# A change to a kernel

A Trainium2 kernel in raw Bass. Each change is traced through the code before it is run; then its result is given, and at the end why.

## The inputs

From the reference program:

~~~python
D_MODEL = 1024
BATCH = 1
SEQ = 512
DEPTH = 1
CHUNK = 64
Q_BLOCK = 128
NORM_EPS = 1e-6
MLA_HEADS = 8
MLA_Q_RANK = 384
MLA_KV_RANK = 256
MLA_NOPE = 64
MLA_ROPE = 32
MLA_QK_DIM = MLA_NOPE + MLA_ROPE
MLA_V = 64
ROPE_THETA = 10000.0
FOX_HEADS = 8
FOX_HEAD_DIM = 64
FOX_WIDTH = FOX_HEADS * FOX_HEAD_DIM
SSM_HEADS = 16
SSM_HEAD_DIM = 64
SSM_INNER = SSM_HEADS * SSM_HEAD_DIM
SSM_GROUPS = 2
SSM_STATE = 128
SSM_CONV = 4
SSM_XBC = SSM_INNER + 2 * SSM_GROUPS * SSM_STATE
D_FF = 2816
FFN_CONV = 3
N_BRANCH = 3
MLA_OUT = MLA_HEADS * MLA_V
MLA_IN = MLA_Q_RANK + MLA_KV_RANK + MLA_ROPE
FOX_IN = 3 * FOX_WIDTH + FOX_HEADS
SSM_IN = SSM_INNER + SSM_XBC + SSM_HEADS
GATE_IN = N_BRANCH * D_MODEL
D_IN = MLA_IN + FOX_IN + SSM_IN + GATE_IN
PLE_DIM = 256
BRANCH_WIDTH = D_MODEL // 2
N_BRANCH_2 = 4
SG_BLOCK = 128
SG_GROUPS = 4
SG_WIDTH = BRANCH_WIDTH
GLA_HEADS = 4
GLA_DK = 64
GLA_DV = BRANCH_WIDTH // GLA_HEADS
GLA_RANK = 16
GLA_TAU = 16.0
ATT_HEADS = 8
ATT_BAND = 9
def setup_inputs(seed=0):
    out = dict(first_inputs(seed))
    for name, value in second_inputs(seed + 1).items():
        if name != "x":
            out[name + "_2"] = value
    return out
def setup_inputs(seed=0):
    import zlib
    import numpy as np
    out = dict(_drawn_inputs(seed))
    spreads = {}
    factors = {'norm_mix_g': 3.041,
     'b_gate': 8.0,
     'mla_q_norm_g': 8.0,
     'mla_kv_norm_g': 8.0,
     'mla_q_gain': 8.0,
     'mla_k_gain': 8.0,
     'fox_q_gain': 8.0,
     'fox_k_gain': 8.0,
     'ssm_conv_b': 22.78,
     'ssm_D': 180.979,
     'ssm_norm_g': 20.242,
     'norm_ffn_g': 3.566,
     'ffn_conv_b': 7.219,
     'sg_ln_g_2': 42.073,
     'sg_ln_b_2': 172.765,
     'gla_b_a_2': 5.881,
     'gla_norm_g_2': 37.459,
     'conv_dw_b_2': 19.132,
     'conv_ln_g_2': 145.233,
     'conv_ln_b_2': 200.0,
     'b_gate_2': 29.6,
     'norm3_g_2': 200.0,
     'b_ple_gate_2': 200.0,
     'norm1_g_2': 2.783,
     'sg_b_2': 29.363,
     'gla_w_a2_2': 3.502,
     'att_rel_bias_2': 24.466,
     'norm2_g_2': 8.0,
     'p_2': 8.0,
     'w_ple_gate_2': 8.0,
     'w_ple_2': 8.0}
    for name, (base, spread) in spreads.items():
        noise = np.random.default_rng([zlib.crc32(name.encode()), seed]).standard_normal(out[name].shape)
        drawn = base * np.exp(spread * noise) if base else spread * noise
        out[name] = __import__('jax').numpy.asarray(drawn.astype(out[name].dtype))
    for name, factor in factors.items():
        out[name] = (out[name] * factor).astype(out[name].dtype)
    return out
~~~

## The kernel

This version passes the check below. Parts that the changes do not touch are left out, as marked.

~~~python
from contextlib import ExitStack
import numpy as np
import concourse.bass as bass
from concourse import mybir
F32 = mybir.dt.float32
F32R = mybir.dt.float32r
I32 = mybir.dt.int32
ALU = mybir.AluOpType
ACT = mybir.ActivationFunctionType
AX = mybir.AxisListType.X
P = 128
EPS = 1e-6
# ... lines 13 to 17 left out
def build(nc, A, out):
    S, DM = A["x"].shape[1:]
    NT = S // P
    KT = DM // P
    ROPE = 32
    NOPE = 64
    DQ = NOPE + ROPE
    HEADS = 8
    HD = 64
    SH = A["ssm_D"].shape[1]
    QR = A["mla_w_uq"].shape[1]
    KVR = A["mla_w_ukv"].shape[1]
    DFF = A["ffn_w_down"].shape[1]
    FT = DFF // P
    FA = FT // 2 + 1
    RING = 3
# ... lines 34 to 39 stand in the diff
            return ctx.enter_context(nc.sbuf_tensor(name, shape, dt))
# ... lines 41 to 46 stand in the diff
        with ExitStack() as again:
            WL = again.enter_context(nc.sbuf_tensor("WL", [P, RING, SLAB], F32R))
        W = sb("W", [P, RING, SLAB])
# ... lines 50 to 54 left out
        ident = sb("ident", [P, P])
        ones = sb("ones", [P, P])
        mask = sb("mask", [P, S])
        tri = sb("tri", [P, P])
        stat = sb("stat", [P, 64])
        stat2 = sb("stat2", [P, 64])
# ... lines 61 to 70 left out
        hb = sb("hb", [P, 8])
# ... lines 72 to 77 left out
        def at(off, *shape, area=None):
            n = int(np.prod(shape))
            v = (arena if area is None else area)[:, off:off + n]
            if len(shape) == 1:
                return v
            names = "abcd"[:len(shape)]
            return v.rearrange(f"p ({' '.join(names)}) -> p {' '.join(names)}",
                               **{c: s for c, s in zip(names, shape)})
        def bc(ap, shape):
            return ap.to_broadcast(shape)
        pe_done = sem("pe_done")
# ... lines 89 to 98 left out
        consts = sem("consts")
        rows_zero = sem("rows_zero")
        first_params_in = sem("first_params_in")
# ... lines 102 to 107 stand in the diff
        dve_chain = sem("dve_chain")
        pool_chain = sem("pool_chain")
        var_ready = sem("var_ready")
# ... lines 111 to 116 stand in the diff
        head_squares = sem("head_squares")
        dve_taps = sem("dve_taps")
        pool_taps = sem("pool_taps")
# ... lines 120 to 123 left out
        heads_ready = sem("heads_ready")
        probs_ready = sem("probs_ready")
        soft_ready = sem("soft_ready")
        f_ready = sem("f_ready")
# ... lines 128 to 213 left out
        GLU, CONV = 23040, 6144
        first_params = [p for p in place if p[1] < P]
        slab_of = {}
        def use(eng, name):
            eng.wait_ge(pe_done, R[name] + 1)
            return ps[R[name] % NB]
        def freed(ins, name):
            ins.then_inc(bank_free[R[name] % NB], 1)
        def taken(eng, name):
            eng.wait_ge(bank_free[R[name] % NB], R[name] // NB + 1)
# ... lines 224 to 228 left out
        def _(pe):
            parts = [0]
            def bank(name):
                r = len(R)
                R[name] = r
                slab_of[name] = len(slabs) - 1
                if r >= NB:
                    pe.wait_ge(bank_free[r % NB], r // NB)
                return ps[r % NB]
            def slab(kt, cols, *pieces):
                i = len(slabs)
                slabs.append((kt, cols, pieces))
                release.append(None)
                pe.wait_ge(slab_lo, i + 1)
                return [w[:, i % RING, 0:kt * cols].rearrange("p (k n) -> p k n", k=kt) for w in (WH, WL)]
            def slab_read():
                release[-1] = (pe_done, len(R))
# ... lines 246 to 252 left out
            def gemm_f(name, w, kt, c0, tiles, src, n0=0):
                for c in range(tiles):
                    b = bank((name, n0 + c))
                    for k in range(kt):
                        sl = slice(c0 + c * P, c0 + (c + 1) * P)
                        mm = product(b[:, :], [x[:, k, sl] for x in w], src(k), k == 0, k == kt - 1)
                    mm.then_inc(pe_done, 1)
            def gemm_t(name, w, kt, c0, n, src, half=0):
                for t in range(NT):
                    b = bank((name, t, half))
                    for k in range(kt):
                        mm = product(b[:, 0:n], src(k, t), [x[:, k, c0:c0 + n] for x in w], k == 0, k == kt - 1)
                    mm.then_inc(pe_done, 1)
            def gemm_t_long(name, full, c0, src, half=0, k0=0, kn=None):
                kn = KT if kn is None else kn
                banks = [bank((name, t, half)) for t in range(NT)]
                starts = list(range(kn % 4 - 4 if kn % 4 else 0, kn, 4))
                for ks in starts:
                    kt = ks + 4 - max(ks, 0)
                    ks = max(ks, 0)
                    w = slab(kt, 512, full[:, k0 + ks:k0 + ks + kt, c0:c0 + 512])
                    last_slab = ks + kt == kn
                    for t in range(NT):
                        for k in range(kt):
                            mm = product(banks[t][:, :], src(ks + k, t), [x[:, k, :] for x in w],
                                         ks + k == 0, last_slab and k == kt - 1)
                        if last_slab:
                            mm.then_inc(pe_done, 1)
                    if not last_slab:
                        mm.then_inc(slab_part, 1)
                        parts[0] += 1
                        release[-1] = (slab_part, parts[0])
                for t in range(NT):
                    slab_of[name, t, half] = len(slabs) - 1
                slab_read()
# ... lines 288 to 292 left out
            def hn(k):
                normed(k)
                return HH[:, k, :], HL[:, k, :]
            def hnt(k, t):
# ... lines 297 to 300 left out
            def win(c0, c1, name="w_in"):
                return A[name][0, :, c0:c1].rearrange("(k p) n -> p k n", p=P)
            def norm(tag, n):
                banks = [bank((tag, k)) for k in range(KT)]
                for t in range(NT):
                    pe.wait_ge(xn_ready, NT * n + t + 1)
                    for k in range(KT):
                        tr = pe.transpose(banks[k][:, t * P:(t + 1) * P],
                                          at(XN, NT, DM)[:, t, k * P:(k + 1) * P], ident[:, :])
# ... lines 310 to 316 stand in the diff
                    if s < N:
                        h, t = divmod(s, NT)
                        b = bank((tag, "S", s))
                        n = (t + 1) * P
                        if s == 0:
# ... lines 322 to 327 stand in the diff
                        b = bank((tag, "PT", i))
                        if i == 0:
                            keep_clock(b, KEEP["weights"])
                        pe.wait_ge(probs_ready, base + i + 1)
                        for kb in range(t + 1):
                            tr = pe.transpose(b[:, kb * P:(kb + 1) * P], p[:, i % 4, kb * P:(kb + 1) * P],
                                              ident[:, :])
                        tr.then_inc(pe_done, 1)
                    i = s - LAG_O
                    if 0 <= i < N:
# ... lines 338 to 340 left out
                        for kb in range(t + 1):
                            mm = pe.matmul(b[:, 0:HD], pts[:, i % 3, kb * P:(kb + 1) * P],
                                           v[:, kb, h * HD:(h + 1) * HD], start=(kb == 0), stop=(kb == t))
                        mm.then_inc(pe_done, 1)
                taken(pe, (tag, "O", N - 1))
                for k in range(4):
                    b = bank((tag, "OT", k))
                    for t in range(NT):
                        tr = pe.transpose(b[:, t * P:(t + 1) * P], o[:, t, k * P:(k + 1) * P], ident[:, :])
                    tr.then_inc(pe_done, 1)
            def turn_heads(tag, which, src, d):
                for h in range(HEADS):
                    b = bank((tag, which, h))
                    for t in range(NT):
                        tr = pe.transpose(b[0:d, t * P:(t + 1) * P], src[:, t, h, 0:d], ident[:, :])
                    tr.then_inc(pe_done, 1)
            def pe_init():
                pe.wait_ge(consts, 1)
                pe.wait_ge(first_params_in, 16 * len(first_params))
                pe.transpose(bank(("par", 0))[:, 0:P], rows[:, 0, :], ident[:, :]).then_inc(pe_done, 1)
            def pe_mla():
# ... lines 362 to 369 left out
                for i in range(1, NPAR):
                    b = bank(("par", i))
                    pe.transpose(b[:, 0:P], rows[:, i, :], ident[:, :]).then_inc(pe_done, 1)
                sq = at(15360, 5, S)
                cg = pair(2048, 5)
                taken(pe, ("c", 5))
                b = bank("kr")
                for t in range(NT):
                    tr = pe.transpose(b[:, t * ROPE:(t + 1) * ROPE], at(1024, S)[0:ROPE, t * P:(t + 1) * P],
                                      ident[0:ROPE, 0:ROPE])
# ... lines 380 to 390 stand in the diff
                    gemm_t("uq", w, 3, 0, 384, lambda k, t: [c[:, k, t * P:(t + 1) * P] for c in cg], half)
                    slab_read()
                w = slab(2, HEADS * P, A["mla_w_ukv"][0].rearrange("(k p) n -> p k n", p=P))
# ... lines 394 to 430 stand in the diff
                    w = slab(KT, 256, win(2216 + 256 * q, 2472 + 256 * q))
                    gemm_t("z", w, KT, 0, 256, hnt, q)
                    slab_read()
                def turn_conv(c):
# ... lines 435 to 437 left out
                    for t in range(NT):
                        tr = pe.transpose(b[:, t * P:(t + 1) * P], src[:, t * P:(t + 1) * P], ident[:, :])
                    tr.then_inc(pe_done, 1)
# ... lines 441 to 455 left out
                SS = at(19456, S)
                b = bank("ss")
                pe.wait_ge(ssm_rows, 3)
                for t in range(NT):
                    tr = pe.transpose(b[:, t * P:(t + 1) * P], SS[:, t * P:(t + 1) * P], ident[:, :])
                tr.then_inc(pe_done, 1)
                b = bank("cdec")
                EB = at(22536, NT, P)
                for t in range(NT):
                    mm = pe.matmul(b[:, t * SH:(t + 1) * SH], EB[0:SH, t, :], ident[0:SH, 0:SH],
                                   start=True, stop=True)
                mm.then_inc(pe_done, 1)
# ... lines 468 to 470 left out
                def yturn(t):
                    for half in range(2):
                        b = bank(("yT", t, half))
                        pe.wait_ge(yn_ready, t + 1)
                        for k in range(4):
                            tr = pe.transpose(b[:, k * P:(k + 1) * P],
                                              at(12288, NT, DM)[:, t, (4 * half + k) * P:(4 * half + k + 1) * P],
                                              ident[:, :])
                        tr.then_inc(pe_done, 1)
                for t in range(NT):
# ... lines 481 to 483 left out
                    for g in range(2):
                        mm = pe.matmul(b[:, g * P:(g + 1) * P], BC[:, g, tok], BC[:, 2 + g, tok],
                                       start=True, stop=True)
                    mm.then_inc(pe_done, 1)
                    def arow(q):
# ... lines 489 to 493 left out
                        mm.then_inc(pe_done, 1)
                    arow(0)
                    arow(1)
                    if t > 0:
                        taken(pe, ("up", t - 1, 1))
                        for g in range(2):
                            b = bank(("yo", t, g))
                            pe.matmul(b[:, :], BC[:, 2 + g, tok], St[:, g * 512:(g + 1) * 512],
                                      start=True, stop=True).then_inc(pe_done, 1)
                    if t < NT - 1:
                        for g in range(2):
# ... lines 505 to 508 left out
                            pe.matmul(b[:, :], Bt[:, t, g * P:(g + 1) * P], xw[:, g * 512:(g + 1) * 512],
                                      start=True, stop=True).then_inc(pe_done, 1)
                    pe.wait_ge(xdt_ready, t + 1)
                    for q in range(4):
# ... lines 513 to 520 left out
                        if q % 2 == 1:
                            mm.then_inc(pe_done, 1)
# ... lines 523 to 779 left out
        def _(pool):
            chain = [0]
            def link(ins):
                chain[0] += 1
                ins.then_inc(pool_chain, 1)
                pool.wait_ge(pool_chain, chain[0])
# ... lines 786 to 805 left out
            def pool_ssm():
# ... lines 807 to 809 left out
                TS = at(19968, NT, P)
# ... lines 811 to 816 left out
                for t in range(NT):
# ... lines 818 to 826 left out
                    pool.tensor_tensor(hv(x), hv(x), bc(drow[:, :].unsqueeze(2), HQ), ALU.mult).then_inc(xd_ready, 1)
# ... lines 828 to 851 left out
            def pool_band():
# ... lines 853 to 855 left out
                pool.dma_start(rel_dram, bc(at(18752, 640)[0:HEADS, :].unsqueeze(1), [HEADS, P, 640])).then_inc(rel_out, 16)
# ... lines 857 to 874 left out
        def _(act):
            chain = [0]
            roots = [0]
            made = [0]
            def split(upto):
                while made[0] < min(upto + 1, len(slabs)):
                    j = made[0]
                    n = slabs[j][0] * slabs[j][1]
                    act.wait_ge(slab_in[j % RING], 16 * loaded(j))
                    act.activation(WH[:, j % RING, 0:n], W[:, j % RING, 0:n], ACT.Copy).then_inc(slab_hi, 1)
                    made[0] += 1
            def result(name):
                split(slab_of[name] + 1)
                return use(act, name)
            def link(ins):
                chain[0] += 1
                ins.then_inc(act_chain, 1)
                act.wait_ge(act_chain, chain[0])
            def root(view):
                roots[0] += 1
                act.wait_ge(var_ready, roots[0])
                act.activation(view, view, ACT.Sqrt).then_inc(root_ready, 1)
            def act_init():
                xr = A["x"][0].rearrange("(t p) d -> p t d", p=P)
                for t in range(NT):
                    act.dma_start(X[:, t, :], xr[:, t, :]).then_inc(x_in[t], 16)
                act.wait_ge(rows_zero, 1)
                for ap, start, n in first_params:
                    act.dma_start(rows[start % P:start % P + n, start // P, 0:ap.shape[1]], ap)\
                        .then_inc(first_params_in, 16)
            def square(t):
                act.activation(at(JUNK, NT, DM)[:, t, :], X[:, t, :], ACT.Square, accum_out=stat[:, t:t + 1])\
# ... lines 907 to 912 stand in the diff
                    if tag is None:
                        act.wait_ge(x_in[t], 16)
                    else:
                        taken(act, (tag, t, 1))
                    square(t)
                if n == 0:
                    split(1)
                    taken(act, ("par", 0))
# ... lines 921 to 927 stand in the diff
                    if s < N:
                        n = (s % NT + 1) * P
# ... lines 930 to 935 stand in the diff
                        b = use(act, (tag, "PT", i))
                        if i >= 3:
                            use(act, (tag, "O", i - 3))
                        freed(act.activation(pts[:, i % 3, 0:n], b[:, 0:n], ACT.Copy), (tag, "PT", i))
                for k in range(4):
                    b = use(act, (tag, "OT", k))
                    freed(act.activation(dst[:, k, :], b[:, :], ACT.Copy), (tag, "OT", k))
            def act_turn(tag, which, dst, d, gcol):
                for h in range(HEADS):
                    b = use(act, (tag, which, h))
                    freed(act.activation(dst[0:d, h, :], b[0:d, :], ACT.Copy, scale=gq[0:d, gcol:gcol + 1]), (tag, which, h))
            def act_mla():
# ... lines 948 to 954 stand in the diff
                freed(act.activation(at(1024, S)[0:ROPE, :], b[0:ROPE, :], ACT.Copy), ("c", 5))
                split(slab_of["kr"] + 2)
                root(stat[:, 0:8])
                act.wait_ge(cos_arg, 1)
# ... lines 959 to 965 stand in the diff
                    ins = act.activation(sq[:, t], Q[:, t], ACT.Square)
                ins.then_inc(head_squares, 1)
                root(stat2[:, 0:32])
                act.wait_ge(rst_ready, 1)
                for half in range(2):
                    for t in range(NT):
# ... lines 972 to 974 left out
                        act.activation(K[:, t, hs, 0:NOPE], bv[:, :, 0:NOPE], ACT.Copy, scale=stat[:, 4 + t:5 + t])
                        freed(act.activation(V[:, t, hs, :], bv[:, :, NOPE:P], ACT.Copy, scale=stat[:, 4 + t:5 + t]), ("ukv", t, half))
                taken(act, ("ukv", NT - 1, 1))
# ... lines 978 to 988 stand in the diff
                link(act.activation(a, v, ACT.Abs))
# ... lines 990 to 1016 stand in the diff
                    for t in range(NT):
                        b = result(("z", t, q))
# ... lines 1019 to 1021 left out
                def silu(c):
                    act.wait_ge(acc_ready, c + 1)
                    dst = acc[:, c % 2, :] if c < 8 else BC[:, c - 8, :]
                    act.activation(dst, acc[:, c % 2, :], ACT.Silu).then_inc(act_ready, 1)
# ... lines 1026 to 1038 left out
                SS = at(19456, S)
# ... lines 1040 to 1057 left out
                def scale(t):
                    act.wait_ge(ssm_rs, t + 1)
                    act.activation(xt[:, t, :], xt[:, t, :], ACT.Copy, scale=stat[:, t:t + 1]).then_inc(yn_ready, 1)
# ... lines 1061 to 1071 left out
            def act_gates(tag, kts, bname, sums):
# ... lines 1073 to 1075 left out
                for n, kt in enumerate(kts):
# ... lines 1077 to 1080 left out
                    for k in range(kt):
                        act.activation(ys[:, k0 + k, :], at(y0 + k * S, S), ACT.Copy).then_inc(hi_ready, 1)
                    y0 += kt * S
                    for cc in range(2):
# ... lines 1085 to 1092 left out
                        if n == len(kts) - 1:
                            for c in range(4):
# ... lines 1095 to 1097 left out
                                act.activation(mg[:, k, :], MG[:, k, :], ACT.Copy).then_inc(hi_ready, 1)
# ... lines 1099 to 1268 left out
        def _(dve):
# ... lines 1270 to 1273 left out
            def split(upto):
                while made[0] < min(upto + 1, len(slabs)):
                    j = made[0]
                    n = slabs[j][0] * slabs[j][1]
                    dve.wait_ge(slab_hi, j + 1)
                    dve.tensor_tensor(WL[:, j % RING, 0:n], W[:, j % RING, 0:n], plain(WH[:, j % RING, 0:n]),
                                      ALU.subtract).then_inc(slab_lo, 1)
                    made[0] += 1
            def result(name):
                split(slab_of[name] + 1)
                return use(dve, name)
            def copied(name):
                split(slab_of[name] + 1)
                taken(dve, name)
# ... lines 1288 to 1295 left out
            def link(ins):
                chain[0] += 1
                ins.then_inc(dve_chain, 1)
                dve.wait_ge(dve_chain, chain[0])
            def rstd(view, n):
                roots[0] += 1
                dve.tensor_scalar(view, view, 1.0 / n, EPS, ALU.mult, ALU.add).then_inc(var_ready, 1)
                dve.wait_ge(root_ready, roots[0])
                link(dve.reciprocal(view, view))
# ... lines 1305 to 1308 left out
            def dve_tables():
# ... lines 1310 to 1345 left out
                dve.tensor_scalar(hb[0:SH, 4:5], hb[0:SH, 5:6], -1.0, None, ALU.mult).then_inc(par_ready, 1)
                dve.wait_ge(par_ready, 1)
            def scaled(t, nth, dst):
                dve.wait_ge(ssq_ready, SSQ[nth] + t + 1)
# ... lines 1350 to 1355 stand in the diff
                        if half == 1:
                            scaled(t, n, at(XN, NT, DM)[:, t, :]).then_inc(xn_ready, 1)
                if tag is None:
                    taken(dve, ("par", 0))
                    for t in range(NT):
                        scaled(t, n, at(XN, NT, DM)[:, t, :]).then_inc(xn_ready, 1)
# ... lines 1362 to 1368 stand in the diff
                    if s < N:
                        t = s % NT
                        n = (t + 1) * P
                        b = use(dve, (tag, "S", s))
                        if s >= 4:
                            use(dve, (tag, "PT", s - 4))
# ... lines 1375 to 1380 stand in the diff
                        b = use(dve, (tag, "O", i))
                        dve.wait_ge(probs_ready, base + i + 1)
                        link(dve.reciprocal(rowinv[:, i:i + 1], rowsum[:, i:i + 1]))
                        freed(dve.tensor_scalar(o[:, t, h * HD:(h + 1) * HD], b[:, 0:HD], rowinv[:, i:i + 1],
                                               None, ALU.mult), (tag, "O", i))
            def head_norm(T, sq, d, col0, nth):
                Tv = T.rearrange("p t h d -> p (t h) d")[:, :, 0:d]
                sv = sq.rearrange("p (a d) -> p a d", d=d)
                st = stat2[:, col0:col0 + 32]
                dve.wait_ge(head_squares, nth)
                link(dve.tensor_reduce(st, sv, AX, ALU.add))
                rstd(st, d)
                link(dve.tensor_tensor(Tv, Tv, bc(st.unsqueeze(2), [P, 32, d]), ALU.mult))
            def rope(T, gain, tmp):
                H2 = ROPE // 2
                Tv = T.rearrange("p t h d -> p (t h) d")
# ... lines 1397 to 1408 left out
            def dve_mla():
                Q, K = at(7168, NT, HEADS, DQ), at(10240, NT, HEADS, DQ)
                ch, cl = split_at(2048, 5, S), split_at(2048 + 5 * S, 5, S)
                for i in range(5):
# ... lines 1413 to 1418 stand in the diff
                                        [P, NT, HEADS, ROPE])), "kr")
                split(slab_of["kr"] + 2)
                b = use(dve, "cstat")
# ... lines 1422 to 1425 left out
                dve.nop().then_inc(rst_ready, 1)
                dve_tables()
                Qf = at(7168, NT, HEADS * DQ)
                for half in range(2):
                    for t in range(NT):
                        b = result(("uq", t, half))
# ... lines 1432 to 1473 stand in the diff
                def take(c):
                    b = use(dve, ("xtok", c))
                    src = b[:, :].rearrange("p (t f) -> p t f", t=NT)
                    dst = xt[:, :, c * P:(c + 1) * P] if c < 8 else Bt[:, :, (c - 8) * P:(c - 7) * P]
                    freed(dve.tensor_copy(dst, src), ("xtok", c))
                for c in range(12):
# ... lines 1480 to 1486 left out
                    for j in range(1, 4):
                        ins = dve.scalar_tensor_tensor(y, r[:, j:j + S], pcol("ssm_w", 12 * j + c), y,
# ... lines 1489 to 1491 left out
                    ins.then_inc(acc_ready, 1)
                    if 2 <= c < 12:
                        take(c - 2)
                SS = at(19456, S)
                v, a = at(23552, S)[0:SH, :], at(24064, S)[0:SH, :]
                w = at(24576, S)[0:SH, :]
                EB = at(22536, NT, P)
                split(slab_of["z", 0, 2])
                dve.wait_ge(soft_ready, 2)
# ... lines 1501 to 1504 left out
                for t in range(NT):
                    tok = slice(t * P, (t + 1) * P)
                    ins = dve.tensor_tensor_scan(SS[0:SH, tok], bc(ones[0:SH, 0:1], [SH, P]), a[:, tok], 0.0,
                                                 ALU.mult, ALU.add)
                ins.then_inc(ssm_rows, 1)
# ... lines 1510 to 1515 left out
                last = dve.tensor_copy(EB[0:SH, :, :],
                                       bc(SS[96:96 + SH, :].rearrange("p (t l) -> p t l", t=NT)[:, :, P - 1:P],
                                          [SH, NT, P]))
                last.then_inc(ssm_rows, 1)
                split(slab_of["z", 0, 3] + 1)
                TS, CD = at(19968, NT, P), stat2[:, 0:NT * SH]
# ... lines 1522 to 1536 left out
                def variance(t):
# ... lines 1538 to 1540 left out
                    dve.tensor_scalar(v, v, 1.0 / DM, EPS, ALU.mult, ALU.add).then_inc(var_ready, 1)
                def reciprocal(t):
                    dve.wait_ge(root_ready, roots[0])
                    dve.reciprocal(stat[:, t:t + 1], stat[:, t:t + 1]).then_inc(ssm_rs, 1)
# ... lines 1545 to 1920 left out
    shape = inputs["x"].shape
# ... lines 1922 to 1925 left out
~~~

## The check

Each version is built for the chip and then run in the instruction-level simulator with its race detector on. The run must end, and the outputs must be finite and agree with the reference within bounds. A version can fail by a data race, a semaphore race, a deadlock, NaN or inf, wrong values, a read of memory that it has not written, or a refusal by the build. The simulator fills memory that was never written with NaN and refuses most reads of bytes that still belong to an earlier tile.

## Change 1, to the kernel above

~~~diff
--- before.py
+++ after.py
@@ -34,6 +34,8 @@
     SLAB = 256 * KT
     NB = 8
     LAG_T, LAG_O = 3, 5
+    FK_AT, FT_AT, FV_AT = 4, 10, 18
+    FQ_NORM, FK_NORM = 7, 13
     stages = STAGES if STOP is None else STAGES[:STAGES.index(STOP) + 1]
     with ExitStack() as ctx:
         def sb(name, shape, dt=F32):
@@ -41,6 +43,15 @@
         def sem(name):
             return ctx.enter_context(nc.semaphore(name))
         X = sb("X", [P, NT, DM])
+        spare = X[:, :, :].rearrange("p t d -> p (t d)")
+        def beside(off, *shape):
+            n = int(np.prod(shape))
+            v = spare[:, off:off + n]
+            if len(shape) == 1:
+                return v
+            names = "abcd"[:len(shape)]
+            return v.rearrange(f"p ({' '.join(names)}) -> p {' '.join(names)}",
+                               **{c: s for c, s in zip(names, shape)})
         HH, HL = sb("HH", [P, KT, S], F32R), sb("HL", [P, KT, S], F32R)
         AREA = 25600
         WH = sb("WH", [P, RING, SLAB], F32R)
@@ -102,6 +113,7 @@
         params_in = sem("params_in")
         small_in = sem("small_in")
         x_in = [sem(f"x_in{t}") for t in range(NT)]
+        x_again = sem("x_again")
         ple_added = sem("ple_added")
         out_done = sem("out_done")
         act_chain = sem("act_chain")
@@ -111,6 +123,9 @@
         root_ready = sem("root_ready")
         par_ready = sem("par_ready")
         ssq_ready = sem("ssq_ready")
+        square_sums = sem("square_sums")
+        head_sums = sem("head_sums")
+        squares_in = sem("squares_in")
         xn_ready = sem("xn_ready")
         mask_ready = sem("mask_ready")
         glu_ready = sem("glu_ready")
@@ -310,7 +325,7 @@
                         if t == NT - 1:
                             tr.then_inc(pe_done, 1)
                 waited[:] = [tag, 0]
-            def attention(tag, nth, before, lhs, rhs, v, p, pts, o):
+            def attention(tag, nth, before, lhs, rhs, v, p, pts, o, beside_scores=None):
                 N = HEADS * NT
                 base = N * nth
                 for s in range(N + LAG_O):
@@ -322,6 +337,8 @@
                             keep_clock(b, KEEP["scores"])
                             taken(pe, before)
                         pe.matmul(b[:, 0:n], lhs(h, t), rhs(h, n), start=True, stop=True).then_inc(pe_done, 1)
+                        if beside_scores is not None:
+                            beside_scores(s)
                     i = s - LAG_T
                     if 0 <= i < N:
                         t = i % NT
@@ -380,11 +397,11 @@
                 tr.then_inc(pe_done, 1)
                 b = bank("cstat")
                 taken(pe, ("c", 4))
-                for j, (k0, kn) in enumerate(((0, 3), (3, 2))):
+                pe.wait_ge(square_sums, 2)
+                for j, k in enumerate((0, 3)):
                     for t in range(NT):
-                        for k in range(kn):
-                            mm = pe.matmul(b[:, 4 * j + t:4 * j + t + 1], sq[:, k0 + k, t * P:(t + 1) * P],
-                                           ones[:, 0:1], start=(k == 0), stop=(k == kn - 1))
+                        mm = pe.matmul(b[:, 4 * j + t:4 * j + t + 1], sq[:, k, t * P:(t + 1) * P],
+                                       ones[:, 0:1], start=True, stop=True)
                 mm.then_inc(pe_done, 1)
                 for half in range(2):
                     w = slab(3, 384, A["mla_w_uq"][0].rearrange("(k p) n -> p k n", p=P)[:, :, half * 384:half * 384 + 384])
@@ -394,37 +411,41 @@
                 for half in range(2):
                     gemm_t("ukv", w, 2, half * 512, 512, lambda k, t: [c[:, 3 + k, t * P:(t + 1) * P] for c in cg], half)
                 slab_read()
+                full = A["w_in"][0].rearrange("(k p) n -> p k n", p=P)
+                gemm_t_long("fq", full, 672, hnt)
+                w = slab(KT, P, win(2208, 2208 + P))
+                gemm_f("fsm", w, KT, 0, 1, hn)
+                slab_read()
                 pe.wait_ge(heads_ready, 1)
                 turn_heads("mla", "QT", at(7168, NT, HEADS, DQ), DQ)
                 pe.wait_ge(heads_ready, 2)
                 turn_heads("mla", "KT", at(10240, NT, HEADS, DQ), DQ)
                 QT, KT_ = at(15360, HEADS, S), at(19456, HEADS, S)
+                def beside_scores(s):
+                    if s == FK_AT:
+                        gemm_t_long("fk", full, 1184, hnt)
+                    elif s == FT_AT:
+                        pe.wait_ge(f_ready, 1)
+                        b = bank("FT")
+                        Fc = at(6144, S)
+                        for t in range(NT):
+                            tr = pe.transpose(b[:, t * HEADS:(t + 1) * HEADS], Fc[0:HEADS, t * P:(t + 1) * P],
+                                              ident[0:HEADS, 0:HEADS])
+                        tr.then_inc(pe_done, 1)
+                    elif s == FV_AT:
+                        gemm_t_long("fv", full, 1696, hnt)
                 attention("mla", 0, ("mla", "KT", HEADS - 1), lambda h, t: QT[0:DQ, h, t * P:(t + 1) * P],
                           lambda h, n: KT_[0:DQ, h, 0:n],
-                          at(13312, NT, 512), at(2048, 4, S), at(4096, 3, S), at(23552, NT, 512))
+                          at(13312, NT, 512), at(2048, 4, S), at(4096, 3, S), at(23552, NT, 512), beside_scores)
             def pe_fox():
-                full = A["w_in"][0].rearrange("(k p) n -> p k n", p=P)
-                gemm_t_long("fq", full, 672, hnt)
-                gemm_t_long("fk", full, 1184, hnt)
-                w = slab(KT, P, win(2208, 2208 + P))
-                gemm_f("fsm", w, KT, 0, 1, hn)
-                slab_read()
-                gemm_t_long("fv", full, 1696, hnt)
-                pe.wait_ge(f_ready, 1)
-                b = bank("FT")
-                Fc = at(24704, S)
-                for t in range(NT):
-                    tr = pe.transpose(b[:, t * HEADS:(t + 1) * HEADS], Fc[0:HEADS, t * P:(t + 1) * P],
-                                      ident[0:HEADS, 0:HEADS])
-                tr.then_inc(pe_done, 1)
                 pe.wait_ge(heads_ready, 3)
-                turn_heads("fox", "QT", at(4096, NT, HEADS, 66), 66)
+                turn_heads("fox", "QT", beside(0, NT, HEADS, 66), 66)
                 pe.wait_ge(heads_ready, 4)
-                turn_heads("fox", "KT", at(6208, NT, HEADS, 66), 66)
-                QT, KT_ = at(10368, HEADS, S), at(14464, HEADS, S)
+                turn_heads("fox", "KT", at(7168, NT, HEADS, 66), 66)
+                QT, KT_ = at(15360, HEADS, S), at(19456, HEADS, S)
                 attention("fox", 1, ("fox", "KT", HEADS - 1), lambda h, t: QT[0:66, h, t * P:(t + 1) * P],
                           lambda h, n: KT_[0:66, h, 0:n],
-                          at(8320, NT, 512), at(20608, 4, S), at(22656, 3, S), at(18560, NT, 512))
+                          at(9280, NT, 512), at(4096, 4, S), at(11328, 3, S), at(23552, NT, 512))
             def pe_ssm():
                 acc = at(21512, 2, S)
                 def z(q):
@@ -907,6 +928,9 @@
                     .then_inc(ssq_ready, 1)
                 root(stat[:, t:t + 1])
             def act_norm(n, gain, tag=None):
+                if n == 1:
+                    xr = A["x"][0].rearrange("(t p) d -> p t d", p=P)
+                    act.dma_start(X[:, :, :], xr).then_inc(x_again, 16)
                 if tag is not None:
                     act_only_splits(tag)
                 for t in range(NT):
@@ -921,7 +945,7 @@
                 for k in range(KT):
                     b = use(act, (f"n{n + 1}", k))
                     act.activation(HH[:, k, :], b[:, :], ACT.Copy, scale=pcol(gain, k)).then_inc(hi_ready, 1)
-            def attention(tag, nth, p, pts, dst):
+            def attention(tag, nth, p, pts, dst, beside_scores=None):
                 N = HEADS * NT
                 base = N * nth
                 for s in range(N + LAG_T):
@@ -930,6 +954,8 @@
                         taken(act, (tag, "S", s))
                         act.activation(p[:, s % 4, 0:n], p[:, s % 4, 0:n], ACT.Exp, bias=rowneg[:, s:s + 1],
                                        scale=-1.0, accum_out=rowsum[:, s:s + 1]).then_inc(probs_ready, 1)
+                        if beside_scores is not None:
+                            beside_scores(s)
                     i = s - LAG_T
                     if 0 <= i < N:
                         n = (i % NT + 1) * P
@@ -948,7 +974,7 @@
                 cg, sq = split_at(2048, 5, S), at(15360, 5, S)
                 for i in range(5):
                     b = result(("c", i))
-                    act.activation(sq[:, i, :], b[:, :], ACT.Square)
+                    act.activation(sq[:, i, :], b[:, :], ACT.Square).then_inc(squares_in, 1)
                     act.activation(cg[:, i, :], b[:, :], ACT.Copy,
                                    scale=pcol("q_g", i) if i < 3 else pcol("kv_g", i - 3)).then_inc(hi_ready, 1)
                 b = result(("c", 5))
@@ -959,7 +985,7 @@
                 act.activation(hb[0:SH, 5:6], hb[0:SH, 2:3], ACT.Exp)
                 act.activation(cosin[:, :, :, :], cosin[:, :, :, :], ACT.Sin).then_inc(cos_done, 1)
                 Q, K, V = at(7168, NT, HEADS, DQ), at(10240, NT, HEADS, DQ), at(13312, NT, HEADS, HD)
-                split(slab_of["ukv", 0, 0])
+                split(slab_of["ukv", 0, 0] + 1)
                 sq = at(15360, 3072).rearrange("p (t h d) -> p t h d", t=NT, h=HEADS)
                 for t in range(NT):
                     taken(act, ("uq", t, 1))
@@ -978,11 +1004,46 @@
                 taken(act, "kr")
                 act.activation(at(19456, 3072).rearrange("p (a d) -> p a d", d=DQ),
                                K.rearrange("p t h d -> p (t h) d"), ACT.Square).then_inc(head_squares, 1)
+                split(slab_of["fsm", 0])
                 root(stat2[:, 32:64])
+                Qa, Ka, V2 = beside(0, NT, HEADS, 66), at(7168, NT, HEADS, 66), at(9280, NT, 512)
+                for t in range(NT):
+                    b = result(("fq", t, 0))
+                    freed(act.activation(Qa[:, t, :, 0:HD], b[:, :].rearrange("p (h d) -> p h d", h=HEADS), ACT.Copy), ("fq", t, 0))
                 act.wait_ge(par_ready, 1)
+                b = result(("fsm", 0))
+                v, a = at(5632, S)[0:HEADS, :], at(6144, S)[0:HEADS, :]
+                softplus(v, a, b[0:HEADS, :], hb[0:HEADS, 3:4], -1.0, ("fsm", 0))
+                split(slab_of["fk", 0, 0])
                 act_turn("mla", "QT", at(15360, HEADS, S), DQ, 0)
                 act_turn("mla", "KT", at(19456, HEADS, S), DQ, 1)
-                attention("mla", 0, at(2048, 4, S), at(4096, 3, S), at(0, 4, S))
+                def fox_squares(T):
+                    act.activation(beside(2112, 3 * HEADS, HD), T.rearrange("p t h d -> p (t h) d")[:, 0:3 * HEADS, 0:HD], ACT.Square)
+                    act.activation(at(6656, HEADS, HD), T.rearrange("p t h d -> p (t h) d")[:, 3 * HEADS:, 0:HD], ACT.Square)\
+                        .then_inc(head_squares, 1)
+                def beside_scores(s):
+                    if s == FK_AT:
+                        split(slab_of["fk", 0, 0])
+                        for t in range(NT):
+                            b = result(("fk", t, 0))
+                            freed(act.activation(Ka[:, t, :, 0:HD], b[:, :].rearrange("p (h d) -> p h d", h=HEADS), ACT.Copy), ("fk", t, 0))
+                    elif s == FQ_NORM:
+                        taken(act, ("fq", NT - 1, 0))
+                        fox_squares(Qa)
+                    elif s == FQ_NORM + 2:
+                        root(stat2[:, 0:32])
+                    elif s == FK_NORM:
+                        taken(act, ("fk", NT - 1, 0))
+                        act.wait_ge(head_sums, 3)
+                        fox_squares(Ka)
+                    elif s == FK_NORM + 2:
+                        root(stat2[:, 32:64])
+                    elif s == FV_AT:
+                        split(slab_of["fv", 0, 0])
+                        for t in range(NT):
+                            b = result(("fv", t, 0))
+                            freed(act.activation(V2[:, t, :], b[:, :], ACT.Copy), ("fv", t, 0))
+                attention("mla", 0, at(2048, 4, S), at(4096, 3, S), at(0, 4, S), beside_scores)
             def softplus(v, a, ps_in, bias, scale, name):
                 freed(act.activation(v, ps_in, ACT.Identity, bias=bias, scale=scale), name)
                 taken(act, name)
@@ -990,27 +1051,9 @@
                 link(act.activation(a, a, ACT.Exp, scale=-1.0))
                 act.activation(a, a, ACT.Ln, bias=1.0).then_inc(soft_ready, 1)
             def act_fox():
-                Ka, V = at(6208, NT, HEADS, 66), at(8320, NT, 512)
-                for t in range(NT):
-                    b = result(("fk", t, 0))
-                    freed(act.activation(Ka[:, t, :, 0:HD], b[:, :].rearrange("p (h d) -> p h d", h=HEADS), ACT.Copy), ("fk", t, 0))
-                Qa = at(4096, NT, HEADS, 66)
-                for T, off, last in ((Qa, 10368, "fq"), (Ka, 14464, "fk")):
-                    taken(act, (last, NT - 1, 0))
-                    act.activation(at(off, 2048).rearrange("p (a d) -> p a d", d=HD),
-                                   T.rearrange("p t h d -> p (t h) d")[:, :, 0:HD], ACT.Square)\
-                        .then_inc(head_squares, 1)
-                b = result(("fsm", 0))
-                v, a = at(23168, S)[0:HEADS, :], at(23680, S)[0:HEADS, :]
-                softplus(v, a, b[0:HEADS, :], hb[0:HEADS, 3:4], -1.0, ("fsm", 0))
-                for t in range(NT):
-                    b = result(("fv", t, 0))
-                    freed(act.activation(V[:, t, :], b[:, :], ACT.Copy), ("fv", t, 0))
-                root(stat2[:, 0:32])
-                root(stat2[:, 32:64])
-                act_turn("fox", "QT", at(10368, HEADS, S), 66, 2)
-                act_turn("fox", "KT", at(14464, HEADS, S), 66, 3)
-                attention("fox", 1, at(20608, 4, S), at(22656, 3, S), at(2048, 4, S))
+                act_turn("fox", "QT", at(15360, HEADS, S), 66, 2)
+                act_turn("fox", "KT", at(19456, HEADS, S), 66, 3)
+                attention("fox", 1, at(4096, 4, S), at(11328, 3, S), at(2048, 4, S))
             def act_ssm():
                 SZ = at(8192, NT, DM)
                 def z(q):
@@ -1350,6 +1393,8 @@
                 rstd(stat[:, t:t + 1], DM)
                 return dve.tensor_scalar(dst, X[:, t, :], stat[:, t:t + 1], None, ALU.mult)
             def dve_norm(n, gain, tag=None):
+                if n == 1:
+                    dve.wait_ge(x_again, 16)
                 for half in range(2 if tag is not None else 0):
                     for t in range(NT):
                         add(tag, t, half)
@@ -1362,7 +1407,7 @@
                     split(1)
                 for k in range(KT):
                     low_of_product(HL[:, k, :], (f"n{n + 1}", k), pcol(gain, k), HH[:, k, :])
-            def attention(tag, nth, p, mask, o):
+            def attention(tag, nth, p, mask, o, beside_scores=None):
                 N = HEADS * NT
                 base = N * nth
                 for s in range(N + LAG_O + 1):
@@ -1375,6 +1420,8 @@
                         freed(dve.tensor_tensor_reduce(out=p[:, s % 4, 0:n], in0=b[:, 0:n], in1=mask(s // NT)[:, S - n:S],
                                                  scale=1.0, scalar=3.0e38, op0=ALU.add, op1=ALU.min,
                                                  accum_out=rowneg[:, s:s + 1]), (tag, "S", s))
+                        if beside_scores is not None:
+                            beside_scores(s)
                     i = s - LAG_O - 1
                     if 0 <= i < N:
                         h, t = divmod(i, NT)
@@ -1413,6 +1460,12 @@
                     low_of_product(cl[:, i, :], ("c", i), pcol("q_g", i) if i < 3 else pcol("kv_g", i - 3),
                                    ch[:, i, :])
                 split(slab_of["kr"] + 1)
+                sq = at(15360, 5, S)
+                dve.wait_ge(squares_in, 3)
+                link(dve.tensor_tensor(sq[:, 0, :], sq[:, 0, :], sq[:, 1, :], ALU.add))
+                dve.tensor_tensor(sq[:, 0, :], sq[:, 0, :], sq[:, 2, :], ALU.add).then_inc(square_sums, 1)
+                dve.wait_ge(squares_in, 5)
+                dve.tensor_tensor(sq[:, 3, :], sq[:, 3, :], sq[:, 4, :], ALU.add).then_inc(square_sums, 1)
                 b = use(dve, "kr")
                 freed(dve.tensor_copy(K[:, :, :, NOPE:DQ],
                                      bc(b[:, 0:NT * ROPE].rearrange("p (t d) -> p t d", t=NT).unsqueeze(2),
@@ -1432,42 +1485,56 @@
                         freed(dve.tensor_scalar(Qf[:, t, half * 384:half * 384 + 384], b[:, 0:384],
                                                 stat[:, t:t + 1], None, ALU.mult), ("uq", t, half))
                 taken(dve, ("uq", NT - 1, 1))
+                split(slab_of["ukv", 0, 0] + 1)
                 head_norm(Q, at(15360, 3072), DQ, 0, 1)
+                copied(("ukv", NT - 1, 1))
+                split(slab_of["fq", 0, 0])
                 rope(Q, qgr, at(15360, 2048))
                 dve.nop().then_inc(heads_ready, 1)
-                copied(("ukv", NT - 1, 1))
                 taken(dve, "kr")
+                split(slab_of["fsm", 0])
                 head_norm(K, at(19456, 3072), DQ, 32, 2)
                 rope(K, kgr, at(19456, 2048))
                 dve.nop().then_inc(heads_ready, 1)
+                split(slab_of["fk", 0, 0])
+                Qa, Ka = beside(0, NT, HEADS, 66), at(7168, NT, HEADS, 66)
+                def beside_scores(s):
+                    if s == 2:
+                        dve.wait_ge(soft_ready, 1)
+                        v, a = at(5632, S)[0:HEADS, :], at(6144, S)[0:HEADS, :]
+                        link(dve.scalar_tensor_tensor(v, v, 0.0, a, ALU.max, ALU.add))
+                        dve.tensor_tensor_scan(a, bc(ones[0:HEADS, 0:1], [HEADS, S]), v, 0.0, ALU.mult, ALU.subtract)\
+                            .then_inc(f_ready, 1)
+                    elif s == FK_AT:
+                        split(slab_of["fk", 0, 0] + 1)
+                    elif s == FT_AT:
+                        b = use(dve, "FT")
+                        f = b[:, 0:NT * HEADS].rearrange("p (t h) -> p t h", t=NT)
+                        dve.tensor_copy(Qa[:, :, :, HD], f)
+                        freed(dve.tensor_scalar(Ka[:, :, :, HD + 1], f, -1.0, None, ALU.mult), "FT")
+                        dve.memset(Qa[:, :, :, HD + 1], 1.0)
+                        dve.memset(Ka[:, :, :, HD], 1.0)
+                    elif s == FQ_NORM:
+                        fox_norm(Qa, 0, 3)
+                    elif s == FK_NORM:
+                        fox_norm(Ka, 32, 4)
+                    elif s == FV_AT:
+                        split(slab_of["fv", 0, 0] + 1)
                 dve.wait_ge(mask_ready, 1)
-                attention("mla", 0, at(2048, 4, S), lambda h: mask, at(23552, NT, 512))
+                attention("mla", 0, at(2048, 4, S), lambda h: mask, at(23552, NT, 512), beside_scores)
+            def fox_norm(T, col0, nth):
+                Tv = T.rearrange("p t h d -> p (t h) d")[:, :, 0:HD]
+                st = stat2[:, col0:col0 + 32]
+                dve.wait_ge(head_squares, nth)
+                dve.tensor_reduce(st[:, 0:3 * HEADS], beside(2112, 3 * HEADS, HD), AX, ALU.add)
+                ins = dve.tensor_reduce(st[:, 3 * HEADS:], at(6656, HEADS, HD), AX, ALU.add)
+                ins.then_inc(head_sums, 1)
+                link(dve.nop())
+                rstd(st, HD)
+                dve.tensor_tensor(Tv, Tv, bc(st.unsqueeze(2), [P, 32, HD]), ALU.mult).then_inc(heads_ready, 1)
             def dve_fox():
-                Qa, Ka = at(4096, NT, HEADS, 66), at(6208, NT, HEADS, 66)
-                for t in range(NT):
-                    b = result(("fq", t, 0))
-                    freed(dve.tensor_copy(Qa[:, t, :, 0:HD], b[:, :].rearrange("p (h d) -> p h d", h=HEADS)), ("fq", t, 0))
-                split(slab_of["fv", NT - 1, 0] + 1)
-                dve.wait_ge(soft_ready, 1)
-                v, a, sp, Fc = (at(23168 + 512 * i, S)[0:HEADS, :] for i in range(4))
-                link(dve.scalar_tensor_tensor(sp, v, 0.0, a, ALU.max, ALU.add))
-                dve.tensor_tensor_scan(Fc, bc(ones[0:HEADS, 0:1], [HEADS, S]), sp, 0.0, ALU.mult, ALU.subtract)\
-                    .then_inc(f_ready, 1)
-                b = use(dve, "FT")
-                f = b[:, 0:NT * HEADS].rearrange("p (t h) -> p t h", t=NT)
-                dve.tensor_copy(Qa[:, :, :, HD], f)
-                freed(dve.tensor_scalar(Ka[:, :, :, HD + 1], f, -1.0, None, ALU.mult), "FT")
-                link(dve.memset(Qa[:, :, :, HD + 1], 1.0))
-                taken(dve, "FT")
-                taken(dve, ("fq", NT - 1, 0))
-                head_norm(Qa, at(10368, 2048), HD, 0, 3)
-                dve.nop().then_inc(heads_ready, 1)
-                link(dve.memset(Ka[:, :, :, HD], 1.0))
-                taken(dve, ("fk", NT - 1, 0))
-                head_norm(Ka, at(14464, 2048), HD, 32, 4)
-                dve.nop().then_inc(heads_ready, 1)
                 dve.wait_ge(mask_ready, 2)
-                attention("fox", 1, at(20608, 4, S), lambda h: mask, at(18560, NT, 512))
+                attention("fox", 1, at(4096, 4, S), lambda h: mask, at(23552, NT, 512))
             def dve_ssm():
                 raw, acc = at(20480, 2, 516), at(21512, 2, S)
                 xt, Bt = at(12288, NT, DM), at(18432, NT, 256)
~~~

### Trace

**Step 1. The diff, hunk by hunk.**
- Constants: `FK_AT, FT_AT, FV_AT = 4, 10, 18`, `FQ_NORM, FK_NORM = 7, 13`.
- `beside` gives views into X (NT*DM = 4096 floats per partition).
- New semaphores: x_again, square_sums, head_sums, squares_in.
- PE attention: a `beside_scores(s)` hook after score matmul s.
- cstat: two sums per token block, read from sq[:,0] and sq[:,3] after square_sums 2.
- PE mla: fq and fsm gemms before the head turns; fk, FT and fv in the hook. pe_fox keeps turns and attention at new arena offsets.
- act_norm(1) reloads X; dve_norm(1) waits x_again.
- - ACT: hooks after the exp; squares_in per square; new split points; fk and fv copies, fox squares and roots in the hook.
- DVE: hooks after the score reduction; sums of squares; fox_norm; splits; dve_fox shrinks.

**Step 2. Do the X views fit, and is x restored?** Qa takes 4*8*66 = 2112 floats, and the squares take 24*64 = 1536 from 2112, ending at 3648 of 4096. The first write is ACT's fq copy. It waits on pe_done of a product that consumes the normed x, and every `scaled(...)` read of X in `dve_norm` carries `.then_inc(xn_ready, 1)`, for which PE waits. The reload comes in act_norm(1), after ACT has consumed the fox turns of Qa. DVE waits on `dve.wait_ge(x_again, 16)` before its `add`, and ACT's squares wait on `taken(act, (tag, t, 1))`. This holds.

**Step 3. Are the square sums ordered?** Five ACT squares raise squares_in from 1 to 5. DVE waits 3, links 0+1, adds 2 (square_sums 1), waits 5, then adds 3+4 (square_sums 2). PE waits 2 before its matmuls. The two sums cover the 384 and 256 rows, as the old accumulation did. The in-place adds use SBUF operands with the same start partition, so the Trainium skill's quadrant rule for two-input VectorE instructions is met.

**Step 4. Does the slab ring stall before attention?** Call ukv's slab V. Then fq is V+1 and V+2, fsm V+3, fk V+4 and V+5, fv V+6 and V+7. With RING = 3, slab j needs slab j-3 released.
- ACT `split(slab_of["ukv", 0, 0] + 1)` makes V+1, which needs V-2 (uq half 0). PE and DVE can finish that without more from ACT.
- ACT then squares Q, takes the root, copies ukv, squares K, and `split(slab_of["fsm", 0])` makes V+2 and V+3, which need uq half 1 and ukv finished.
- DVE `split(slab_of["fq", 0, 0])` follows `copied(("ukv", NT - 1, 1))` and waits for ACT's V+2. ACT reaches that without needing DVE's later K norm.
- ACT `split(slab_of["fk", 0, 0])` needs fq's two slabs released. PE finishes fq with DVE's V+1 and V+2.

No cycle here.

**Step 5. Arena overlap.** softplus writes 5632..6656, where the low half of cg (4608..7168) lay. fsm's pe_done comes after the ukv matmuls, so cg is finished with. mla p is 2048..4096 and pts 4096..5632, clear of that. Ka (7168..9280) and V2 (9280..11328) cover old Q and part of K; ACT writes them only after consuming both head turns. QT, KT_ and o fill 15360..25600. Disjoint where it matters.

**Step 6. Attention, s = 4, the first hook that blocks.** PE banks counted from S0: S0..S3 = 0..3, PT0 = 4, S4 = 5, fk = 6..9, PT1 = 10, S5 = 11. fk's third bank needs S0 freed and its fourth S1, both done by DVE. ACT's `result(("fk", t, 0))` makes V+6, which needs fsm released, and that has happened. DVE's `split(slab_of["fk", 0, 0] + 1)` waits for that V+6. PE has the low halves V+4 and V+5 already. ACT copies the four banks and frees them. All three engines leave s = 4.

**Step 7. s = 2, the forget-gate scan.** DVE waits soft_ready 1, given before ACT's head turns. f_ready goes to 1, well ahead of PE's use at s = 10. The scan writes `a` at 6144, the address PE reads as Fc.

**Step 8. s = 7, the Q norm. Can DVE leave it?** DVE at s = 7 reduces S7 and frees its bank, then `elif s == FQ_NORM: fox_norm(Qa, 0, 3)`. Inside, `dve.wait_ge(head_squares, nth)` wants 3. ACT at s = 7 passes `taken(act, (tag, "S", s))`, runs exp 7 and issues `fox_squares(Qa)`, so head_squares reaches 3. DVE reduces, raises head_sums, and calls `rstd(st, HD)`. That issues the tensor_scalar with `.then_inc(var_ready, 1)` and then `dve.wait_ge(root_ready, roots[0])`.

Where does ACT give that root? Only at `elif s == FQ_NORM + 2: root(stat2[:, 0:32])`, trip 9, after that trip's exp. To reach it ACT must go through trips 8 and 9, each opening with `taken(act, (tag, "S", s))`. For s = 8 this waits until bank_free reaches the count of S8. The instruction that frees S8 is DVE's `tensor_tensor_reduce` in DVE trip 8, with `(tag, "S", s)` passed to `freed`. DVE is still in trip 7, behind its wait on root_ready.

The cycle: DVE trip 7 waits for ACT's root in trip 9, ACT trip 8 waits for DVE's reduction of S8, and that stands behind DVE's wait in program order.

**Step 9. Can anything break the cycle?** Could root_ready already hold the count? Each `rstd` adds one to DVE's roots and each ACT `root` gives one increment; the preceding `rstd` for K consumed the preceding root, so this count is the next one. Could ACT's wait be met by another bank user? `taken` waits for `R[name] // NB + 1`, which counts S8's own release, and a later user of that bank cannot start first because `bank` waits for the release. Could DVE run trip 8 ahead? The Trainium skill gives VectorE's queue as strict FIFO, and the semaphore wait sits in DVE's stream ahead of it. PE cannot help: it frees no banks and writes no roots.

**Step 10. Remaining places.** The K norm has the same form: DVE waits at s = 13, ACT's root stands at s = 15. The split at s = 18 for fv resembles step 6. The left-out lines around attention's PT and O stages do not alter step 8, whose waits are printed.

**Step 11. Weighing.** No race or unwritten read shows up before s = 7 of the mla attention. The cycle in step 8 depends on no timing: every schedule reaches it. The forecast is that the run stops with VectorE waiting on root_ready and ScalarE on the bank of score 8, a deadlock.

Verdict before the run: it deadlocks (chance of passing: 4 in 100).

### Result

The version failed with a data race.

~~~text
RaceCondition: Single-core race (core 0)
READ(stat2) without proper synchronization with prior op WRITE(stat2) which is DVE instruction #130, but this READ is only synchronized with DVE instructions through #129.
Prior Instruction I-14231 : DVE TensorReduce wait:S[head_squares]>=3 out=[dt.float32@stat2_set:[[64, 128], [1, 24]]] in=[dt.float32@X_set+2112:[[4096, 128], [64, 24], [1, 64]]] op=AluOpType.add axis=AxisListType.X 
Current Instruction I-14235 : DVE TensorScalarPtr wait:S[dve_chain]>=51 out=[dt.float32@stat2_set:[[64, 128], [1, 32]]] in=[dt.float32@stat2_set:[[64, 128], [1, 32]], 0.015625, 0.000001] op0=AluOpType.mult reverse0=False op1=AluOpType.add reverse1=False apply_transpose=False is_tensor_scalar_addr=False is_scalar_tensor_tensor=False is_tensor_tensor_scan=False negate_second_output=False  update:S[var_ready]++1
~~~

## Trying a fix

The read of `stat2` by `rstd`'s tensor_scalar (I-14235) is not ordered after the 24-column reduction (I-14231, DVE #130). Its wait, `dve_chain` 51, is fed by `link(dve.nop())`; a nop signals no completion of the reductions, so coverage ends at #129. The change's `fox_norm` set this off. The last reduction already raises `head_sums`, so waiting on counts 1 and 2 there covers both reductions. Two printed faults lie behind it. `act.wait_ge(head_sums, 3)` sees only Q's single increment, K's coming after the squares it guards: it must be 1. Step 8's cycle, repeated at 13, also stands: VectorE holds trips 7 and 13 for roots that ScalarE issues two trips later. Each root must directly follow its squares, needing no later score.

~~~diff
--- before.py
+++ after.py
@@ -1031,11 +1031,9 @@
                         taken(act, ("fq", NT - 1, 0))
                         fox_squares(Qa)
-                    elif s == FQ_NORM + 2:
                         root(stat2[:, 0:32])
                     elif s == FK_NORM:
                         taken(act, ("fk", NT - 1, 0))
-                        act.wait_ge(head_sums, 3)
+                        act.wait_ge(head_sums, 1)
                         fox_squares(Ka)
-                    elif s == FK_NORM + 2:
                         root(stat2[:, 32:64])
                     elif s == FV_AT:
@@ -1530,5 +1528,5 @@
                 ins = dve.tensor_reduce(st[:, 3 * HEADS:], at(6656, HEADS, HD), AX, ALU.add)
                 ins.then_inc(head_sums, 1)
-                link(dve.nop())
+                dve.wait_ge(head_sums, nth - 2)
                 rstd(st, HD)
                 dve.tensor_tensor(Tv, Tv, bc(st.unsqueeze(2), [P, 32, HD]), ALU.mult).then_inc(heads_ready, 1)
~~~

The new wait takes its count from the second reduction, behind the first in VectorE's order. `nth - 2` gives 1 and 2, matching one increment per norm; K's increment follows ScalarE's wait for 1. In trips 7 and 13 ScalarE needs only the sums and VectorE only the squares and root, so both leave. Remaining risk is a later fault in the reused X and arena ranges or the slab order at 18, whose load code is left out. Chance of passing: 80 in 100.

The patched version passed the check.

The run confirms that the patch's two hunks together pass; the patched version was not run on a chip. It cures the race. The edits for the count and the roots had no run of their own. "Each root must directly follow its squares" is too strong: putting VectorE's wait for the root in a later trip also breaks the cycle. Given up is the intended two-trip gap between squares and root.

## Why change 1 failed

The Trainium skill's PSUM page gives the rule: a nop runs on the sequencer, which waits only for dispatch. Before, `link(dve.tensor_reduce(st, sv, AX, ALU.add))` protected the read. A chip could be harmed: the VectorE page measures stale same-engine reads without a semaphore, a just-written tail included. One intervening VectorE op removed staleness there, so the second reduction, directly before the reader, is the likelier victim (not run).

The trace in hindsight. Step 8 passed over the fault: "DVE reduces, raises head_sums, and calls `rstd(st, HD)`" never asks what orders the reductions before the read, nor mentions `link(dve.nop())`. Comparing it with `head_norm` would have shown the completion moved onto a nop. Step 11's "No race or unwritten read shows up before s = 7" is not contradicted by the run, but it stops one trip short: the race is in trip 7 itself, where the reading `tensor_scalar` is issued before the wait on `root_ready`. Its forecast that the run stops in a deadlock was wrong: the run stopped at the race.

The step 8 cycle itself stands in the failing code, only later (not run alone). The patched version lacks it: each root is issued in the trip in which VectorE waits for it.

Step 10's "same form" missed another hang, the wait for a `head_sums` count of 3 before K's squares. The patched version waits there for 1, which Q's sums supply.

To carry over. When a helper that linked its reduction is split into several, check that something orders all of them before the read, such as a wait on an increment which a producing instruction or a drain carries, and which covers all of them; an increment on a trailing nop, with no wait or drain between the work and the nop, does not show that the work issued before it has completed. Check this before following later waits.
